# A change to a kernel

A Trainium2 kernel in Tile. Each change is traced through the code before it is run; then its result is given, and at the end why.

## The inputs

From the reference program:

~~~python
D_MODEL = 1024
BATCH = 1
SEQ = 512
DEPTH = 1
N_META = 16
NORM_EPS = 1e-6
SSM_WIDTH = D_MODEL // 2
SSM_GROUP = 16
SSM_GROUPS = SSM_WIDTH // SSM_GROUP
SSM_STATE = 64
ML_WIDTH = D_MODEL
ML_HEADS = 4
ML_HEAD_DIM = ML_WIDTH // ML_HEADS
ML_CHUNK = 64
ML_CONV = 4
ML_QKV_BLOCK = 4
PEER_HEADS = 8
PEER_NKEYS = 128
PEER_EXPERTS = PEER_NKEYS * PEER_NKEYS
PEER_TOPK = 16
PEER_QDIM = 256
PEER_HALF = PEER_QDIM // 2
PEER_TOKEN_BLOCK = 256
IN_COLS = SSM_WIDTH + 2 * ML_WIDTH + 2 * D_MODEL
kernel_name = "hybrid_s5_mlstm_peer_block"
~~~

The reference program's inputs, by name, type and shape:

~~~text
x: float32 [1, 512, 1024]
meta_tokens: float32 [16, 1024]
norm1_g: float32 [1, 1024]
w_in: float32 [1, 1024, 4608]
ssm_a_re: float32 [1, 32, 64]
ssm_a_im: float32 [1, 32, 64]
ssm_log_dt: float32 [1, 32]
ssm_b_re: float32 [1, 32, 64, 16]
ssm_b_im: float32 [1, 32, 64, 16]
ssm_c_re: float32 [1, 32, 16, 64]
ssm_c_im: float32 [1, 32, 16, 64]
ssm_d: float32 [1, 512]
ssm_w_glu: float32 [1, 512, 512]
ssm_b_glu: float32 [1, 512]
w_ssm_out: float32 [1, 512, 1024]
ml_conv_w: float32 [1, 4, 1024]
ml_conv_b: float32 [1, 1024]
ml_wq: float32 [1, 256, 4, 4]
ml_wk: float32 [1, 256, 4, 4]
ml_wv: float32 [1, 256, 4, 4]
ml_w_if: float32 [1, 3072, 8]
ml_b_if: float32 [1, 8]
ml_norm_g: float32 [1, 1024]
ml_skip: float32 [1, 1024]
w_ml_out: float32 [1, 1024, 1024]
w_out: float32 [1, 1024, 1024]
norm2_g: float32 [1, 1024]
peer_w_q: float32 [1, 1024, 2048]
peer_sub_keys: float32 [1, 8, 2, 128, 128]
peer_u: float32 [1, 16384, 1024]
peer_v: float32 [1, 16384, 1024]
final_norm_g: float32 [1024]
~~~

## The kernel

This version passes the check below. Parts that the changes do not touch are left out, as marked.

~~~python
import math
from contextlib import ExitStack
import numpy as np
import concourse.bass as bass
import concourse.tile as tile
from concourse import mybir
from concourse.masks import make_identity
from concourse._compat import with_exitstack
F32 = mybir.dt.float32
F32R = mybir.dt.float32r
BF16 = mybir.dt.bfloat16
F16 = mybir.dt.float16
I32 = mybir.dt.int32
U32 = mybir.dt.uint32
AF = mybir.ActivationFunctionType
OP = mybir.AluOpType
AX = mybir.AxisListType
PSUM = bass.MemoryType.PSUM
DRAM = bass.MemoryType.DRAM
P = 128
D = 1024
NK = D // P
NM = 16
S = 512
T = NM + S
NT = S // P
# ... lines 27 to 34 left out
DH = 256
PH = 8
NKEY = 128
TOPK = 16
NSEG = 2 * PH
NEG = -3.0e38
CNT = [TOPK // (a + 1) for a in range(TOPK)]
NCAND = sum(CNT)
TB = 32
MS = TB
# ... lines 45 to 49 left out
def f32(ap):
    return ap.bitcast(F32)
@with_exitstack
def tile_hybrid_block(ctx: ExitStack, tc: tile.TileContext, a: dict, out: bass.AP, dbg: dict | None = None):
    nc = tc.nc
    V, A, PE, GP, SY = nc.vector, nc.scalar, nc.tensor, nc.gpsimd, nc.sync
    def dump(name, ap):
        if dbg is not None and name in dbg:
            SY.dma_start(dbg[name], ap)
    cst = ctx.enter_context(tc.tile_pool(name="cst", bufs=1))
    dram = ctx.enter_context(tc.tile_pool(name="dram", bufs=1, space=DRAM))
    ident = cst.tile([P, P], F32, name="ident")
    make_identity(nc, ident)
    def split(hi, lo, src, eng=V):
        A.activation(hi, src, AF.Copy)
        return eng.tensor_tensor(lo, src, f32(hi), op=OP.subtract)
    def mm3(ps, lh, ll, rh, rl, first, last, pin=None):
        i_ = PE.matmul(ps, lh, rh, start=first, stop=False)
# ... lines 68 to 70 left out
        return PE.matmul(ps, ll, rh, start=False, stop=last)
    def rsqrt(o, e, t, p, pin=lambda i_: i_):
        i_ = pin(V.tensor_scalar(o.bitcast(I32), e.bitcast(I32), -0.5, float(0x5f3759df), op0=OP.mult, op1=OP.add))
        pin(V.tensor_tensor(t, o, o, op=OP.mult))
        pin(V.tensor_tensor(t, t, e, op=OP.mult))
        pin(V.tensor_scalar(p, t, 0.375, -1.25, op0=OP.mult, op1=OP.add))
        pin(V.tensor_tensor(t, t, p, op=OP.mult))
        pin(V.scalar_tensor_tensor(o, t, 1.875, o, op0=OP.add, op1=OP.mult))
        pin(V.tensor_tensor(t, o, o, op=OP.mult))
        pin(V.scalar_tensor_tensor(t, t, -0.5, e, op0=OP.mult, op1=OP.mult))
        return i_, pin(V.scalar_tensor_tensor(o, t, 1.5, o, op0=OP.add, op1=OP.mult))
    def rsqrt_cols(pool, ms, n, tag, scale=1.0, more=None, pin=lambda i_: i_):
# ... lines 83 to 85 left out
        elif scale == 1.0:
            V.tensor_scalar(e, ms, EPS, None, op0=OP.add)
        else:
            V.tensor_scalar(e, ms, scale, EPS, op0=OP.mult, op1=OP.add)
        o = pool.tile([P, n], F32, name=f"{tag}o", tag=f"{tag}o")
        t = pool.tile([P, n], F32, name=f"{tag}t", tag=f"{tag}t")
        p = pool.tile([P, n], F32, name=f"{tag}p", tag=f"{tag}p")
        rsqrt(o, e, t, p, pin)
# ... lines 94 to 106 stand in the diff
    with es:
        lng = es.enter_context(tc.tile_pool(name="lng", bufs=1))
        wp = es.enter_context(tc.tile_pool(name="wp", bufs=2))
        sm = es.enter_context(tc.tile_pool(name="sm", bufs=1))
        ps = es.enter_context(tc.tile_pool(name="ps", bufs=4, space=PSUM))
        pt = es.enter_context(tc.tile_pool(name="pt", bufs=4, space=PSUM))
        phase = {}
        nblk = [0]
        NG = 20
# ... lines 116 to 125 left out
        def wload(src, name, nk=NK, eng=SY):
            raw = wp.tile([P, NK, P], F32, tag="wraw", name=f"{name}_w", bufs=2)
            eng.dma_start(raw[:, :nk] if len(src.shape) == 3 else raw.rearrange("p (b k) n -> p b k n", b=2), src)
            return raw
        def wblock(src, name, nk=NK, raw=None, on=None):
            if raw is None:
                raw = wload(src, name, nk)
            hi = wp.tile([P, NK, P], F32R, tag="whi", name=f"{name}_h")
            lo = wp.tile([P, NK, P], F32R, tag="wlo", name=f"{name}_l")
            nblk[0] += 1
# ... lines 136 to 144 stand in the diff
                mybir.DependencyClass.Sync, mybir.DependencyReason.SCHED_ONLY), reason="order")
            return ins
        def small(name, shape, src=None, eng=None, dt=F32):
            t = sm.tile(list(shape), dt, name=name)
            if src is not None:
                (eng or GP).dma_start(t, src)
            return t
# ... lines 152 to 160 stand in the diff
        wu = [None] * 4
        for k in range(0, NK, 2):
            SY.dma_start(xr[k // 4][:, k % 4:k % 4 + 2], a["xt"][k // 2])
            if k < 4:
                wu[k // 2] = wload(a["w_in"][k // 2], f"wu{k // 2}", eng=A)
        par = sm.tile([P, sum(n for _, n in PAR)], F32, name="par")
        SY.dma_start(par, a["par"])
        pv, o = {}, 0
# ... lines 169 to 177 left out
        GP.memset(bif, 0.0)
        for n in range(2):
            GP.dma_start(bif[H * n:H * (n + 1)], a["b_if"][:, n:n + 1])
        phase["pool"] = p5.enter_context(tc.tile_pool(name="p5", bufs=1))
        parb = half("parb", "pD0", (P, 4, NP_, CH))
        SY.dma_start(parb.rearrange("p x q c -> p (x q c)"), a["parb"])
        b_r, b_i, c_r, c_i = (parb[:, n] for n in range(4))
        wif = half("wif", "pBr", (P, 3, NK, 4, 8))
        SY.dma_start(wif.rearrange("p n k d g -> p (n k d g)"), a["w_if"])
# ... lines 187 to 189 left out
        GP.memset(bmask, 1.0)
        GP.affine_select(bmask, bmask, pattern=[[-4, 32], [0, 4]], compare_op=OP.is_ge, fill=0.0, base=0,
                         channel_multiplier=1)
        GP.affine_select(bmask, bmask, pattern=[[4, 32], [0, 4]], compare_op=OP.is_ge, fill=0.0, base=3,
                         channel_multiplier=-1)
        def blockdiag(o, w, b0, nb, eng=GP):
            sh = [P, nb, 32, 4]
            tt(o.rearrange("p b (n d) -> p b n d", d=4), w[:, b0:b0 + nb].unsqueeze(2).to_broadcast(sh),
               bmask.unsqueeze(1).to_broadcast(sh), OP.mult, eng)
        ion = s5p[:, 5].rearrange("p q c -> p (q c)")[:, :NC_]
        GP.iota(ion, pattern=[[1, NC_]], base=0, channel_multiplier=0, allow_small_or_imprecise_dtypes=True)
        ones = small("ones", (P, 1))
        GP.memset(ones, 1.0)
        xnh = [xnp.tile([P, 4, T], F32R, tag="xn", name=f"xnh{j}") for j in range(2)]
        xnl = [xnp.tile([P, 4, T], F32R, tag="xn", name=f"xnl{j}") for j in range(2)]
        wu0 = [wp.tile([P, NK, P], F32R, tag=f"w{x}", name=f"wu0_{x[0]}") for x in ("hi", "lo")]
        nblk[0] += 1
# ... lines 207 to 209 left out
        for k in range(NK):
            x_, h_, l_ = (x[k // 4][:, k % 4] for x in (xr, xnh, xnl))
            xhs = A.activation(h_, x_, AF.Copy, scale=g1[:, k:k + 1])
            later(xhs, ahead)
            ahead = xhs
            V.scalar_tensor_tensor(l_, x_, g1[:, k:k + 1], f32(h_), op0=OP.mult, op1=OP.subtract)
            if k < 2:
                h = slice(4 * k, 4 * k + 4)
                ahead = later(A.activation(wu0[0][:, h], wu[0][:, h], AF.Copy), xhs)
                tt(wu0[1][:, h], wu[0][:, h], f32(wu0[0][:, h]), OP.subtract)
            elif k == NK - 1:
                wu[0] = wu0
                wu[1] = wblock(a["w_in"][1], "wu1", raw=wu[1], on=xhs)
        sq = half("sqt", "mix0")
        for k in range(NK):
            o = sq[:, (0, 1, 2, 3)[k] if k < 2 else 2 + k % 2]
            later(A.activation(o, xr[k // 4][:, k % 4], AF.Square), xhs)
# ... lines 227 to 234 left out
        root = rsqrt_cols(sm, sums, len(CT), "n1", scale=1.0 / D)
        nts = [ptr(f"nt{n}", (P, 272)) for n in range(2)]
        nt = small("nt", (P, T))
        for n, c in enumerate(CT):
            m, o = c.stop - c.start, 272 * (n // 3)
            PE.matmul(nts[n // 3][:, c.start - o:c.stop - o], root[:m, n:n + 1].to_broadcast([m, P]), ident[:m, :m],
# ... lines 241 to 248 left out
        later(tt(ar, lam_r, dts, OP.mult), xsc)
        later(tt(th, lam_i, dts, OP.mult), xsc)
# ... lines 251 to 254 left out
        V.tensor_scalar(nn, nn, MAGIC, None, op0=OP.subtract)
# ... lines 256 to 265 left out
        sn, cs, rab = sp("sn"), sp("cs"), sp("rab")
# ... lines 267 to 276 left out
        def cmul(o_r, o_i, x_r, x_i, y_r, y_i, t, eng=V):
# ... lines 278 to 309 left out
        def proj(hi, lo, ps_, rhs, nk=NK):
# ... lines 311 to 336 left out
        V.tensor_reduce(wqk, wt4, axis=AX.X, op=OP.add)
# ... lines 338 to 348 left out
        V.tensor_scalar(r8, r8, float(L), None, op0=OP.mult)
# ... lines 350 to 353 left out
        V.tensor_scalar(nt_, nt_, MAGIC, None, op0=OP.subtract)
# ... lines 355 to 378 left out
        def xmproj(b):
# ... lines 380 to 382 left out
            hi, lo = wblock(a["w_in"][4 + b], f"wx{b}")
# ... lines 384 to 423 left out
        def gsgate(b, w=None):
            hi, lo = w or wblock(a["w_in"][20 + b], f"wgs{b}")
# ... lines 426 to 548 left out
        V.tensor_scalar(yt_, et_, 2.0, None, op0=OP.add)
# ... lines 550 to 555 left out
        V.scalar_tensor_tensor(zt_, zt_, 1.0, yt_, op0=OP.add, op1=OP.mult)
        V.tensor_scalar(xt_, xt_, 0.0, None, op0=OP.min)
# ... lines 558 to 568 left out
        V.tensor_tensor_scan(fl, rst, lf, 0.0, op0=OP.mult, op1=OP.add)
        V.tensor_tensor_scan(mr, lf, li, 0.0, op0=OP.add, op1=OP.max)
# ... lines 571 to 590 left out
        for b in range(4):
            if b % 2 == 0:
                wb2 = wblock(a["w_glu"][b:b + 2].rearrange("b p k n -> p b k n"), f"wglu{b}")
            hi, lo = (x[:, b % 2 * 4:b % 2 * 4 + 4] for x in wb2)
# ... lines 595 to 601 left out
        for b in range(NK):
            if b % 2 == 0:
                wb2 = wblock(a["w_ssm_out"][b:b + 2].rearrange("b p k n -> p b k n"), f"wso{b}")
            hi, lo = (x[:, b % 2 * 4:b % 2 * 4 + 4] for x in wb2)
# ... lines 606 to 609 left out
        def zproducts(h):
            ps_ = [(ptr, pmm)[i // 2](f"z{h}{i}", (P, DH)) for i in range(NT)]
            for kk in range(2):
                hi, lo = (x.rearrange("p (k c) n -> p k (c n)", c=2) for x in wblock(
# ... lines 614 to 692 left out
        GP.affine_select(cmask, cmask, pattern=[[1, P]], compare_op=OP.is_ge, fill=-1.0e30, base=0,
                         channel_multiplier=-1)
        gm = [half(f"gm{j}", f"xmt{j}", (P, 4, S)) for j in range(2)]
        def gmgate(b, on=None):
            hi, lo = wblock(a["w_in"][28 + b], f"wgm{b}")
# ... lines 698 to 725 left out
        for h in range(H):
# ... lines 727 to 747 left out
            hs = quart(f"hs{h}", (P, NT, DH))
# ... lines 749 to 784 left out
        for j in range(2):
            dump(f"ym{j}", xct[j])
# ... lines 787 to 793 left out
        for b in range(NK):
            hi, lo = wblock(a["w_ml_out"][b], f"wmo{b}")
            p = pmm(f"mo{b}")
            proj(hi, lo, p, lambda k: [x[k // 4][:, k % 4] for x in (ymh, yml)])
# ... lines 798 to 801 left out
            split(mxh[b // 4][:, b % 4], mxl[b // 4][:, b % 4], mb)
        for j in range(2):
            dump(f"mix{j}", mix[j])
        def wout(c, slots):
            got = []
            for n in range(2):
                th = half(f"woh{c}{n}", slots[2 * n], (P, 4, 512), F32R)
                tl = half(f"wol{c}{n}", slots[2 * n + 1], (P, 4, 512), F32R)
                for m in range(2):
                    raw = wp.tile([P, 2, 512], F32, tag="wraw", name=f"wo{c}{n}{m}", bufs=2)
                    SY.dma_start(raw, a["w_out"][c, 2 * n + m])
                    split(th[:, 2 * m:2 * m + 2], tl[:, 2 * m:2 * m + 2], raw, V)
                got += [(th[:, k], tl[:, k]) for k in range(4)]
            return got
        xs, low = [], [None]
        x12, x3q = half("x12", "mix1", (P, 2, D)), half("x3q", "xmt1", (P, 2, D))
        sqj = x3q[:, 1]
        for i in range(NT):
            t = (x0, x12[:, 0], x12[:, 1], x3q[:, 0])[i]
            later(A.dma_start(t, a["x"][i * P:(i + 1) * P, :]), xhs)
            xs.append(t)
        g2, ss2 = None, []
        for c, slots in ((0, ("pA1", "pB0", "mix0", "xmt0")), (1, ("xct0", "xct1", "pA0", "pB1"))):
            wo = wout(c, slots)
            if c == 1:
                g2 = wp.tile([P, D], F32, tag="wraw", name="g2", bufs=2)
                A.dma_start(g2, a["g2"].to_broadcast([P, D]))
                xh = [xnp.tile([P, 4, S], F32R, tag="xn", name=f"x2h{j}") for j in range(2)]
                xl = [xnp.tile([P, 4, S], F32R, tag="xn", name=f"x2l{j}") for j in range(2)]
                wq = [wblock(a["w_q"][s_], f"wq{s_}") for s_ in range(2)]
                qp = []
            def turned_(i, xn):
                first = None
                for j in range(2):
                    p = ptr(f"x2t{i}{j}", (P, 4, P))
                    for k in range(4):
                        i_ = PE.transpose(p[:, k], xn[:, (4 * j + k) * P:(4 * j + k + 1) * P], ident)
                        if i > 1 and not first:
                            tc.keep_in_program_order(i_)
                        first = first or i_
                    low[0] = split(xh[j][:, :, i * P:(i + 1) * P], xl[j][:, :, i * P:(i + 1) * P], p)
            def query(s_, n):
                t = slice(n * S // 2, (n + 1) * S // 2)
                if n == 0:
                    qp.append(pmm(f"q{s_}"))
                proj(*wq[s_], qp[s_][:, t], lambda k: [x[k // 4][:, k % 4, t] for x in (xh, xl)])
                A.copy(qt01[:, s_, t], qp[s_][:, t])
            waiting = []
            for i in range(NT):
                p = pmm(f"wo{i}{c}")
                for k in range(NK):
                    lh, ll = (x[k // 4][:, k % 4, i * P:(i + 1) * P] for x in (mxh, mxl))
                    mm3(p, lh, ll, *wo[k], k == 0, k == NK - 1)
                cc = slice(c * 512, (c + 1) * 512)
                tt(xs[i][:, cc], p, xs[i][:, cc], OP.add)
                if c == 0:
                    ss2.append(sm.tile([P, 2], F32, name=f"ss2{i}"))
                A.activation(sqj[:, cc], xs[i][:, cc], AF.Square, scale=1.0 / math.sqrt(D), accum_out=ss2[i][:, c:c + 1])
                if c == 0:
                    continue
                A.dma_start(h2d[i * P:(i + 1) * P], xs[i])
                rstd = rsqrt_cols(sm, ss2[i][:, 0:1], 1, "n2", more=ss2[i][:, 1:2],
                                  pin=(lambda i_: later(i_, low[0])) if i == 2 else lambda i_: i_)
                if i == 1:
                    xn12, xn3 = half("xn12", "pA1", (P, 2, D)), half("xn3", "pB0", (P, 2, D))
                xn = (xn12[:, 0], xn12[:, 1], xn3[:, 0])[i - 1] if i else x0
                V.scalar_tensor_tensor(xn, xs[i], rstd, g2, op0=OP.mult, op1=OP.mult)
                if i == NT - 1:
                    A.dma_start(xsd, xn[P - MS:])
                waiting.append((i, xn))
                if i < 2:
                    turned_(*waiting.pop())
            if c:
                for s_ in range(2):
                    query(s_, 0)
                    turned_(*waiting.pop(0))
                for s_ in range(2):
# ... lines 879 to 886 stand in the diff
    SD = NTD * P
# ... lines 888 to 898 stand in the diff
        eng.tensor_tensor(o, x, y, op=op)
    es = ExitStack()
    with es:
# ... lines 902 to 908 stand in the diff
        def inorder(ins):
            if loop[0]:
                tc.keep_in_program_order(ins)
            return ins
        clock = [0.0]
        def load(j, eng):
            raw = up.tile([P, NK, P], F32, tag="uraw", name=f"u{j}", bufs=3)
            SY.dma_start(raw, a["ut"][j])
            hi = up.tile([P, NK, P], F32R, tag="uhi", name=f"uh{j}", bufs=3)
# ... lines 918 to 924 stand in the diff
            clock[0] += (k1 - k0) * 0.48
            for k in range(k0, k1):
                mm3(p, hi[:, k], lo[:, k], xh[k // 4][:, k % 4, P:P + SDH], xl[k // 4][:, k % 4, P:P + SDH],
                    k == 0, k == NK - 1)
            if k1 == NK:
                acts[j] = up.tile([P, SDH], F32, tag="act", name=f"act{j}", bufs=RA + 3)
                A.activation(acts[j], p, AF.Gelu_apprx_tanh)
                if j in SP_:
                    SY.dma_start(ad[SP_.index(j)], acts.pop(j))
        e0 = pool.tile([P, P], I32, name="e0")
        w0 = pool.tile([P, P], F32, name="w0")
        hsl = pool.tile([P, P], F32, name="hsl")
        xsi = pool.tile([P, NSIDE], I32, name="xsi")
        hsi = pool.tile([P, NSIDE], F32, name="hsi")
        xrep = qt01.rearrange("p a s -> p (a s)")
        pace = []
        rows = {}
        def after(ins, on):
            if on is not None:
                tc.add_manual_dep(ins.ins, on.ins.name, mybir.DependencyInfo(
                    mybir.DependencyClass.Sync, mybir.DependencyReason.SCHED_ONLY), reason="pace of the gathers")
        def fetch(s_, t):
            rows[s_], c = t, s_ % P
            return GP.indirect_dma_start(out=t, out_offset=None, in_=a["u"] if s_ < P else a["v"],
                                         in_offset=bass.IndirectOffsetOnAxis(ap=e0[:, c:c + 1], axis=0))
        def use(s_, jk):
            g, c = rows.pop(s_), s_ % P
            if s_ < P:
                i_ = V.scalar_tensor_tensor(jk, g, 1.0, x0, op0=OP.mult, op1=OP.mult, accum_out=hsl[:, c:c + 1])
                if s_ == P - 1:
                    inorder(i_)
                    A.activation(hsl, hsl, AF.Gelu_apprx_tanh)
                    i_ = V.tensor_tensor(w0, w0, hsl, op=OP.mult)
            elif c == 0:
                i_ = V.tensor_scalar(ac0, g, w0[:, 0:1], None, op0=OP.mult)
            else:
                i_ = V.scalar_tensor_tensor(ac0, g, w0[:, c:c + 1], ac0, op0=OP.mult, op1=OP.add)
            return i_
        rp = ExitStack()
        rm = rp.enter_context(tc.tile_pool(name="rm", bufs=1, reuse_waits="tile"))
        mp = rp.enter_context(tc.tile_pool(name="mp", bufs=2, space=PSUM))
        pw = rp.enter_context(tc.tile_pool(name="pw", bufs=2, reuse_waits="tile"))
        rq = ExitStack()
        rw = rq.enter_context(tc.tile_pool(name="rq", bufs=2, reuse_waits="tile"))
        sv = [rm.tile([P, PH, 2, TOPK], F32, name=f"sv{i}") for i in range(NT)]
        si = [rm.tile([P, PH, 2, TOPK], U32, name=f"si{i}") for i in range(NT)]
        iot = rm.tile([P, P], F32, name="iot")
# ... lines 972 to 984 stand in the diff
            x = [sum(CNT[:r]) if n == 0 else CNT[r - 1] if r else 0 for r in range(TOPK)]
            while r < (8, TOPK)[n]:
                e = r + 1
                while e < TOPK and x[e] == x[r]:
                    e += 1
                GP.memset(rk[:, n, r:e], float(x[r]))
                r = e
        V.tensor_copy(rk[:, 2], iot[:, :TOPK].unsqueeze(2).to_broadcast([P, TOPK, PH]))
        V.tensor_scalar(rk[:, 0, 8:], rk[:, 2, 8:], float(sum(CNT[:8]) - 8), None, op0=OP.add)
        def top16(vals, idx, src, tmp):
            V.max(vals[:, 0:8], src)
            V.max_index(idx[:, 0:8], vals[:, 0:8], src)
            V.match_replace(tmp, in_to_replace=vals[:, 0:8], in_values=src, imm_value=NEG)
            V.max(vals[:, 8:16], tmp)
# ... lines 999 to 1005 stand in the diff
            else:
                raw = rw.tile([P, NK, P], F32, tag="qraw", name=f"wq{s_}")
# ... lines 1008 to 1014 stand in the diff
                qt = rw.tile([P, S], F32, tag="qt", name=f"qt{s_}")
                A.copy(qt, p)
            sc = mp.tile([P, NT, P], F32, tag="sc", name=f"sc{s_}")
            for i in range(NT):
                PE.matmul(sc[:, i], qt[:, i * P:(i + 1) * P], keys[:, s_], start=True, stop=True)
            for i in ((1, 0, 2, 3) if s_ % 2 else range(NT)):
                tmp = rw.tile([P, P], F32, tag="tk", name=f"tk{s_}{i}")
                top16(sv[i][:, s_ // 2, s_ % 2], si[i][:, s_ // 2, s_ % 2], sc[:, i], tmp)
        prs = {}
# ... lines 1024 to 1034 stand in the diff
            w = prs[i][2].rearrange("p (h k) -> p h k", h=PH)[:, hs]
            cand = pw.tile([P, nh, NCAND], F32, tag="cand", name=f"cand{n_}", bufs=1)
            v = sv[i][:, hs]
            o = r = 0
            while r < TOPK:
                if CNT[r] > 1:
                    n, sh = CNT[r], [P, nh, CNT[r]]
                    tt(cand[:, :, o:o + n], v[:, :, 0, r:r + 1].to_broadcast(sh), v[:, :, 1, :n], OP.add)
                    r += 1
                else:
                    n, sh = TOPK - r, [P, nh, TOPK - r]
                    tt(cand[:, :, o:o + n], v[:, :, 0, r:], v[:, :, 1, 0:1].to_broadcast(sh), OP.add)
                    r = TOPK
                o += n
            ky, d = (pw.tile([P, 2, TOPK, nh], F16, tag=t, name=f"{t}{n_}", bufs=1) for t in ("rky", "rkd"))
            V.tensor_copy(ky, si[i][:, hs].rearrange("p h n r -> p n r h"))
            V.tensor_copy(d[:, :, 0], ky[:, :, 0])
            tt(d[:, :, 1:], ky[:, :, 1:], ky[:, :, :TOPK - 1], OP.subtract)
            yield 2.2
            ci = pw.tile([P, nh, TOPK], U32, tag="ci", name=f"ci{n_}", bufs=1)
            for h in range(nh):
                tmp = pw.tile([P, NCAND], F32, tag="tkc", name=f"tkc{n_}{h}", bufs=1)
                top16(cs[:, h], ci[:, h], cand[:, h], tmp)
                yield 1.3
            sh = [P, TOPK, TOPK, nh]
            cf, cb = (pw.tile([P, TOPK, nh], F16, tag=t, name=f"{t}{n_}", bufs=1) for t in ("cf", "cb"))
            V.tensor_copy(cf, ci.rearrange("p h k -> p k h"))
            ge = pw.tile(sh, F16, tag="ge", name=f"ge{n_}", bufs=1)
            m = pw.tile([P, 3] + sh[1:], F16, tag="m", name=f"m{n_}", bufs=1)
            def each(x):
                return x[:, :, :nh].unsqueeze(2).to_broadcast(sh)
            def total(x):
                r = TOPK // 2
# ... lines 1068 to 1070 left out
            tt(ge, cf.unsqueeze(1).to_broadcast(sh), each(rk[:, 0]), OP.is_ge)
            tt(m[:, 0], ge, each(d[:, 0]), OP.mult)
            yield 1.3 * nh / 4
            tt(m[:, 1], ge, each(rk[:, 1]), OP.mult)
            total(m[:, 0:2].rearrange("p x r k h -> p x r (k h)"))
            yield 2.0 * nh / 4
            tt(cb, cf, m[:, 1, 0], OP.subtract)
            tt(ge, cb.unsqueeze(1).to_broadcast(sh), each(rk[:, 2]), OP.is_ge)
            tt(m[:, 2], ge, each(d[:, 1]), OP.mult)
            total(m[:, 2:3].rearrange("p x r k h -> p x r (k h)"))
            yield 2.2 * nh / 4
            k1, k2 = (m[:, x, 0].rearrange("p k h -> p h k") for x in ((0, 2) if i else (2, 0)))
            V.scalar_tensor_tensor(ef, k1, float(NKEY), k2, op0=OP.mult, op1=OP.add)
            sh = [P, nh, TOPK]
            tt(w, cs, cs[:, :, 0:1].to_broadcast(sh), OP.subtract)
            A.activation(w, w, AF.Exp)
            sm_ = pw.tile([P, nh], F32, tag="sm_", name=f"sm_{n_}")
            V.tensor_reduce(sm_, w, axis=AX.X, op=OP.add)
            V.reciprocal(sm_, sm_)
            tt(w, w, sm_.unsqueeze(2).to_broadcast(sh), OP.mult)
# ... lines 1091 to 1108 stand in the diff
            for r in range(P // MS):
                PE.matmul(p[MS * r:MS * (r + 1)], ident[:, P - MS:], er[:, r], start=True, stop=True)
            V.tensor_copy(xsi, p)
        def sided():
            A.activation(hsi, hsi, AF.Gelu_apprx_tanh)
            p = mp.tile([P, P // MS, NSIDE], F32, tag="tr", name="hsp")
            for r in range(P // MS):
                PE.matmul(p[P - MS:, r], ident[:, MS * r:MS * (r + 1)], hsi, start=True, stop=True)
            w = prs[NT - 1][2][P - MS:].rearrange("p (c r) -> p r c", r=P // MS)
            tt(w, w, p[P - MS:], OP.mult)
        def fetch_early(n, t):
            if n >= NSIDE:
                return fetch(n - NSIDE, t)
            rows["s", n] = t
            return GP.indirect_dma_start(out=t, out_offset=None, in_=a["u"],
                                         in_offset=bass.IndirectOffsetOnAxis(ap=xsi[:, n:n + 1], axis=0))
        def use_early(n, jk):
            if n >= NSIDE:
                return pinned(use(n - NSIDE, jk))
            pinned(V.scalar_tensor_tensor(jk, rows.pop(("s", n)), 1.0, xrep, op0=OP.mult, op1=OP.mult,
                                          accum_out=hsi[:, n:n + 1]))
            if n == NSIDE - 1:
                sided()
        def pinned(ins):
            before = [i for i in nc.cur_bb.bb.instructions[-600:] if i.engine == ins.ins.engine and i is not ins.ins]
            for i in before[-40:]:
# ... lines 1135 to 1141 stand in the diff
                    e["due"].pop(0)
# ... lines 1143 to 1192 stand in the diff
            nt_, dt = c_.stop - c_.start, BF16 if side else F16
            np_ = 3 if side else 2
            ef, w = prs[i][1].rearrange("p h k -> p (h k)"), prs[i][2]
            p = mp.tile([P, 2, P], F32, tag="tr", name=f"et{i}{c_.start}")
            PE.transpose(p[:, 0], ef, ident)
            PE.transpose(p[:, 1], w, ident)
            ei = rw.tile([P, 2, P], I32, tag="ei", name=f"ei{i}{c_.start}", bufs=1)[:, :, :nt_]
            V.tensor_copy(ei[:, 0], p[:, 0, c_])
            V.tensor_scalar(ei[:, 1], ei[:, 0], NKEY - 1, None, op0=OP.bitwise_and)
            V.tensor_scalar(ei[:, 0], ei[:, 0], 7, None, op0=OP.logical_shift_right)
            eb = rw.tile([P, 2, P], F16, tag="eb", name=f"eb{i}{c_.start}", bufs=1)[:, :, :nt_]
            V.tensor_copy(eb, ei)
            wt = rw.tile([P, 2, P], F32, tag="wt", name=f"wt{i}{c_.start}", bufs=1)[:, :, :nt_]
            wb = rw.tile([P, 2, P], F16, tag="wb", name=f"wb{i}{c_.start}", bufs=1)
            wb = wb.bitcast(dt).rearrange("p n t -> p (n t)")[:, :np_ * nt_].rearrange("p (n t) -> p n t", n=np_)
            V.tensor_scalar(wt[:, 0], p[:, 1, c_], 1.0 if side else GS, None, op0=OP.mult)
            for n in range(np_):
                V.tensor_copy(wb[:, n], wt[:, n % 2])
                if n < np_ - 1:
                    tt(wt[:, (n + 1) % 2], wt[:, n % 2], wb[:, n], OP.subtract)
            sh = [P, 4, P, 2]
            io_ = iob.unsqueeze(1).to_broadcast(sh)
            def each(x):
                return x.rearrange("p (a t) -> p a t", t=2).unsqueeze(2).to_broadcast(sh)
            for b in blocks:
                stg = rw.tile([P, NKEY, TB], F32, tag="stg", name=f"stg{i}{b}")
                for q in range(TB // 8):
                    c = slice((b - blocks[0]) * TB + q * 8, (b - blocks[0]) * TB + q * 8 + 8)
                    o1 = rw.tile(sh, dt, tag="o1", name=f"o1{i}{b}{q}")
                    o2 = rw.tile(sh, dt, tag="o2", name=f"o2{i}{b}{q}")
                    ow = rw.tile([P, 2] + sh[1:], dt, tag="ow", name=f"ow{i}{b}{q}")
# ... lines 1224 to 1226 left out
                    if side:
                        ow.append(rw.tile(sh, dt, tag="o1", name=f"o3{i}{b}{q}"))
                    for n in range(np_):
                        tt(ow[n], o2, each(wb[:, n, c]), OP.mult)
                    for h in range(2):
                        p = mp.tile([P, 4, P], F32, tag=("mm", "sc", "tr")[(2 * q + h) % 3], name=f"gp{i}{b}{q}{h}")
                        for t in range(4):
                            for n in range(np_):
                                a_, b_ = 2 * h + t // 2, t % 2
                                PE.matmul(p[:, t], o1[:, a_, :, b_], ow[n][:, a_, :, b_], start=n == 0, stop=n == np_ - 1)
                        t0 = 8 * q + 4 * h
                        A.activation(stg[:, :, t0:t0 + 4].rearrange("p j t -> p t j"), p, AF.Copy,
                                     scale=1.0 if side else 1.0 / GS)
                    clock[0] += 0.46 * np_
# ... lines 1241 to 1247 stand in the diff
                SY.dma_start(acts[j], ad[SP_.index(j)])
            else:
                hidden(j)
        todo = [(j, h) for j in SP_[:-LEFT] for h in range(4)]
# ... lines 1252 to 1258 stand in the diff
                beside()
            while todo and (ntodo - len(todo)) * whole < done[0] * ntodo:
                j, h = todo.pop(0)
# ... lines 1262 to 1299 stand in the diff
        beside(True)
        for j in range(RA):
            ready(j)
        rp.close()
        vp = es.enter_context(tc.tile_pool(name="vp", bufs=2, reuse_waits="tile"))
        acc = es.enter_context(tc.tile_pool(name="acc", bufs=1, space=PSUM))
        op_ = [acc.tile([P, D], F32, name=f"o{i}") for i in range(NTD)]
        ac0 = vp.tile([P, D], F32, name="ac0", bufs=1)
        ops = []
        def products(i, j, wh, wl, vh, vl, pin=None, halves=(0, 1)):
            s_ = slice(i * P, (i + 1) * P)
            for c in halves:
                cc = slice(c * 512, (c + 1) * 512)
                last = mm3(op_[i][:, cc], wh[:, s_], wl[:, s_], vh[:, cc], vl[:, cc], j == 0, j == NKEY - 1, pin)
            return last
        fin = es.enter_context(tc.tile_pool(name="fin", bufs=1, reuse_waits="tile"))
        gf = qt01.rearrange("p a s -> p (a s)")
        hr, sq = [None] * NT, [None] * NT
        cc = [slice(c * 512, (c + 1) * 512) for c in range(2)]
        jq = fin.tile([P, D // 2], BF16, name="jq")
        ss = fin.tile([P, 2, NT], F32, name="ss3")
        def added(i, c, eng=None):
            y, x = hr[i][:, cc[c]], op_[i - 1] if i else ac0
            if sq[i] is None:
                sq[i] = up.tile([P, D], F32, tag="vraw", name=f"sq3{i}", bufs=4)
            inorder(V.tensor_tensor(y, x[:, cc[c]], y, op=OP.add))
            tc.keep_in_program_order(
                A.activation(jq, y, AF.Square, scale=1.0 / math.sqrt(D), accum_out=ss[:, c, i:i + 1]))
            if eng is not None:
                i_ = eng.tensor_tensor(sq[i][:, cc[c]], y, gf[:, cc[c]], op=OP.mult)
                if eng is V:
                    inorder(i_)
        def roots(*of):
            i, n = of[0], len(of)
            r = rsqrt_cols(fin, ss[:, 0, i:i + n], n, f"n3{i}", more=ss[:, 1, i:i + n], pin=inorder)
            return [r[:, k:k + 1] for k in range(n)]
        def scaled(i, c, rs, eng, queue):
            o = hr[i][:, cc[c]]
            if eng is A:
                tc.keep_in_program_order(A.activation(o, sq[i][:, cc[c]], AF.Copy, scale=rs))
            else:
                inorder(V.scalar_tensor_tensor(o, o, rs, gf[:, cc[c]], op0=OP.mult, op1=OP.mult))
            queue.dma_start(out[i * P:(i + 1) * P, cc[c]], o)
        due = 0
        loop[0] = True
        for j in range(NKEY):
            if j + RA < NKEY:
# ... lines 1347 to 1358 stand in the diff
            inorder(V.tensor_tensor(w[:, :SDH].rearrange("p (b t) -> p b t", t=TB), gin[:, :SDH // TB, j % JB],
                                    acts.pop(j).rearrange("p (b t) -> p b t", t=TB), op=OP.mult))
            A.copy(w[:, SDH:], gin[:, SDH // TB, j % JB])
            wh = vp.tile([P, SD], F32R, tag="wh", name=f"wh{j}", bufs=3)
            wl = vp.tile([P, SD], F32R, tag="wl", name=f"wl{j}", bufs=3)
            A.activation(wh, w, AF.Copy)
            vh = vp.tile([P, D], F32R, tag="vhi", name=f"vh{j}", bufs=3)
            vl = vp.tile([P, D], F32R, tag="vlo", name=f"vl{j}", bufs=3)
            inorder(split(vh, vl, raw))
            upto = min(j + 1, NKEY - 6) * (2 * P - NEARLY) // (NKEY - 6)
            for last in (0, 1):
                while due < (upto if last else min(due + 1, upto)):
                    n = NEARLY + due
                    due += 1
                    fetch(n, vp.tile([P, D], F32, tag="gt", name=f"g{n}", bufs=7))
                    inorder(use(n, vp.tile([P, D], BF16, tag="jk", name=f"jk{n}", bufs=1)))
                    if not last:
                        break
                if not last:
                    inorder(V.tensor_tensor(wl, w, f32(wh), op=OP.subtract))
            ops.append((j, wh, wl, vh, vl))
            if j == NKEY - 6:
                after(SY.dma_start(gf, a["gf"].to_broadcast([P, D])), pace[NKEY - 10])
                for i in range(NT):
                    hr[i] = up.tile([P, NK, P], F32, tag=("uraw", "uraw", "uraw", "ulo")[i], name=f"hr{i}", bufs=3) \
                        .rearrange("p k n -> p (k n)")
                    after(SY.dma_start(hr[i], h2d[i * P:(i + 1) * P]), pace[NKEY - 10 + i])
            if j in (NKEY - 4, NKEY - 3):
                if sq[0] is None:
                    sq[0] = up.tile([P, D], F32, tag="ulo", name="sq30", bufs=3)
                added(0, j - (NKEY - 4), V if j == NKEY - 3 else None)
            if j < NKEY - LAST:
                for i in range(NTD):
                    last = products(i, *ops[j])
                pace.append(last)
            elif j == NKEY - 1:
                for i in range(NTD):
                    for c in range(2):
                        for n in range(NKEY - LAST, NKEY):
                            products(i, *ops[n], tc.keep_in_program_order if i or c else None, (c,))
        added(1, 0, V)
        added(1, 1, V)
        r0, r1 = roots(0, 1)
        scaled(1, 0, r1, A, SY)
        added(2, 0, V)
        scaled(1, 1, r1, A, SY)
        added(2, 1)
        scaled(0, 1, r0, A, SY)
        scaled(0, 0, r0, V, SY)
        added(3, 0, V)
        added(3, 1)
        r2, r3 = roots(2, 3)
        scaled(3, 1, r3, V, SY)
        scaled(3, 0, r3, A, A)
        scaled(2, 1, r2, V, SY)
        scaled(2, 0, r2, A, A)
def prepare(inputs):
# ... lines 1416 to 1420 left out
    def cols(v):
# ... lines 1422 to 1429 left out
    q = {"g1": cols(f["norm1_g"]), "a_re": pairs(f["ssm_a_re"][0]), "a_im": pairs(f["ssm_a_im"][0]),
# ... lines 1431 to 1433 left out
         "b_glu": cols(f["ssm_b_glu"][0]),
         "conv_w": f["ml_conv_w"][0].reshape(4, NK, P).transpose(2, 1, 0), "conv_b": cols(f["ml_conv_b"][0]),
         "mnorm_g": cols(f["ml_norm_g"][0]), "skip": cols(f["ml_skip"][0])}
    q["ssm_d"] = cols(f["ssm_d"])
# ... lines 1438 to 1449 left out
    d["g2"] = c(f["norm2_g"].reshape(1, D))
    d["w_q"] = blocks(f["peer_w_q"][0])
    d["keys"] = c(f["peer_sub_keys"][0].reshape(NSEG, NKEY, P).transpose(2, 0, 1))
    d["u"] = c(f["peer_u"][0].reshape(NKEY, NKEY, D).transpose(1, 0, 2).reshape(-1, D))
    d["ut"] = c(f["peer_u"][0].reshape(NKEY, NKEY, NK, P).transpose(1, 3, 2, 0))
# ... lines 1455 to 1469 left out
~~~

## The check

Each version is built for the chip and then run in the instruction-level simulator with its race detector on. The run must end, and the outputs must be finite and agree with the reference within bounds. A version can fail by a data race, a semaphore race, a deadlock, NaN or inf, wrong values, a read of memory that it has not written, or a refusal by the build. The simulator fills memory that was never written with NaN and refuses most reads of bytes that still belong to an earlier tile. Tile gives a tile its slot at its first write; tiles of one tag take their slots in the order in which the code first writes them, while other ready work may be reordered; a deadlock over slots is found when the kernel is built.

## Change 1, to the kernel above

~~~diff
--- before.py
+++ after.py
@@ -94,13 +94,12 @@
         return o
     h2d = dram.tile([S, D], F32, name="h2d")
     xsd = dram.tile([MS, D], F32, name="xsd")
-    gds = dram.tile([P // TB, P, NKEY, TB], F32, name="gds")
     x0 = cst.tile([P, D], F32, name="x0")
     qt01 = cst.tile([P, 2, S], F32, name="qt01")
     xnp = ctx.enter_context(tc.tile_pool(name="xnp", bufs=4))
-    xh, xl, blanks = front(tc, a, dbg, cst, dram, xnp, ident, h2d, xsd, gds, x0, qt01, dump, split, mm3, rsqrt, rsqrt_cols)
-    peer(tc, a, out, dbg, cst, dram, xh, xl, blanks, ident, h2d, xsd, gds, x0, qt01, dump, split, mm3, rsqrt_cols)
-def front(tc, a, dbg, cst, dram, xnp, ident, h2d, xsd, gds, x0, qt01, dump, split, mm3, rsqrt, rsqrt_cols):
+    xh, xl = front(tc, a, dbg, cst, dram, xnp, ident, h2d, xsd, x0, qt01, dump, split, mm3, rsqrt, rsqrt_cols)
+    peer(tc, a, out, dbg, cst, dram, xh, xl, ident, h2d, xsd, x0, qt01, dump, split, mm3, rsqrt_cols)
+def front(tc, a, dbg, cst, dram, xnp, ident, h2d, xsd, x0, qt01, dump, split, mm3, rsqrt, rsqrt_cols):
     nc = tc.nc
     V, A, PE, GP, SY = nc.vector, nc.scalar, nc.tensor, nc.gpsimd, nc.sync
     es = ExitStack()
@@ -136,9 +135,7 @@
             h_ = A.activation(hi[:, :nk], raw[:, :nk], AF.Copy)
             if on is not None:
                 highs.append(later(h_, on))
-            i_ = tt(lo[:, :nk], raw[:, :nk], f32(hi[:, :nk]), OP.subtract, GP if nblk[0] == 2 or nblk[0] > NG + 8 else V)
-            if nblk[0] > NG + 6 and blank:
-                blanks.append(later(SY.dma_start(blank.pop(0), zero.unsqueeze(1).to_broadcast([P, 2, D])), i_))
+            tt(lo[:, :nk], raw[:, :nk], f32(hi[:, :nk]), OP.subtract, GP if nblk[0] == 2 or nblk[0] > NG + 8 else V)
             return hi, lo
         def later(ins, on):
             tc.add_manual_dep(ins.ins, on.ins.name, mybir.DependencyInfo(
@@ -152,9 +149,6 @@
         def tt(o, x, y, op, eng=V):
             return eng.tensor_tensor(o, x, y, op=op)
         zero = qt01.rearrange("p a s -> p (a s)")
-        blanks = []
-        blank = [gds[b, 64 * n:64 * n + 64].rearrange("(q r) j t -> (q r j t)", q=64)
-                 .rearrange("(p c d) -> p c d", p=P, d=D) for b in range(P // TB) for n in range(2)]
         p5 = ExitStack()
         xr = [half(f"xr{j}", f"x{'cm'[j]}t0") for j in range(2)]
         g1 = small("g1", (P, NK), a["par"][:, :NK], A)
@@ -879,8 +873,8 @@
                     query(s_, 1)
         if dbg is not None and "h2" in dbg:
             SY.dma_start(dbg["h2"], h2d)
-    return xh, xl, blanks
-def peer(tc, a, out, dbg, cst, dram, xh, xl, blanks, ident, h2d, xsd, gds, x0, qt01, dump, split, mm3, rsqrt_cols):
+    return xh, xl
+def peer(tc, a, out, dbg, cst, dram, xh, xl, ident, h2d, xsd, x0, qt01, dump, split, mm3, rsqrt_cols):
     nc = tc.nc
     V, A, PE, GP, SY = nc.vector, nc.scalar, nc.tensor, nc.gpsimd, nc.sync
     NTD = NT - 1
@@ -888,11 +882,11 @@
     SDH = SD - MS
     JB = 8
     RA = 6
-    NSP = 102
+    NSP = 66
     SP_ = [j for j in range(NKEY) if j * NSP // NKEY != (j - 1) * NSP // NKEY]
-    NEARLY = 25
+    NEARLY = 20
     NSIDE = MS * P // P
-    LEFT = 10
+    LEFT = 9
     LAST = 3
     GS = 32768.0
     def tt(o, x, y, op, eng=V):
@@ -902,7 +896,7 @@
         pool = es.enter_context(tc.tile_pool(name="pp", bufs=1, reuse_waits="tile"))
         up = es.enter_context(tc.tile_pool(name="up", bufs=2, reuse_waits="tile"))
         hps = es.enter_context(tc.tile_pool(name="hps", bufs=2, space=PSUM))
-        gd = dram.tile([2 * P // TB, P, NKEY, TB], F32, name="gd")
+        gd = dram.tile([NTD * P // TB, P, NKEY, TB], F32, name="gd")
         ad = dram.tile([len(SP_), P, SDH], F32, name="ad")
         acts = {}
         loop = [False]
@@ -918,7 +912,7 @@
             lo = up.tile([P, NK, P], F32R, tag="ulo", name=f"ul{j}", bufs=3)
             inorder(split(hi, lo, raw, eng))
             return hi, lo
-        def hidden(j, k0=0, k1=NK, eng=V):
+        def hidden(j, k0=0, k1=NK, eng=GP):
             if k0 == 0:
                 acts[j] = *load(j, eng), hps.tile([P, SDH], F32, tag="h", name=f"h{j}")
             hi, lo, p = acts[j]
@@ -972,13 +966,6 @@
         GP.iota(iot, pattern=[[1, P]], base=0, channel_multiplier=0, allow_small_or_imprecise_dtypes=True)
         iob = rm.tile([P, P, 2], F16, name="iob")
         V.tensor_copy(iob, iot.unsqueeze(2).to_broadcast([P, P, 2]))
-        cpi = rm.tile([P, 2], I32, name="cpi")
-        GP.iota(cpi, pattern=[[0, 2]], base=0, channel_multiplier=1)
-        V.tensor_scalar(cpi[:, 0:1], cpi[:, 0:1], 5, 19, op0=OP.logical_shift_right, op1=OP.logical_shift_left)
-        V.tensor_scalar(cpi[:, 1:2], cpi[:, 1:2], TB - 1, None, op0=OP.bitwise_and)
-        cpf = rm.tile([P, 2], F32, name="cpf")
-        V.tensor_copy(cpf, cpi)
-        tt(cpf[:, 0:1], cpf[:, 0:1], cpf[:, 1:2], OP.add)
         rk = rm.tile([P, 3, TOPK, PH], F16, name="rk")
         for n in (0, 1):
             r = 0
@@ -999,7 +986,6 @@
             V.max_index(idx[:, 8:16], vals[:, 8:16], tmp)
         keys = rw.tile([P, NSEG, P], F32, name="keys", bufs=1)
         SY.dma_start(keys, a["keys"])
-        lows = []
         def scores(s_):
             if s_ < 2:
                 qt = qt01[:, s_]
@@ -1008,7 +994,7 @@
                 SY.dma_start(raw, a["w_q"][s_])
                 hi = rw.tile([P, NK, P], F32R, tag="qhi", name=f"wqh{s_}")
                 lo = rw.tile([P, NK, P], F32R, tag="qlo", name=f"wql{s_}")
-                lows.append(split(hi, lo, raw, GP))
+                split(hi, lo, raw, GP)
                 p = mp.tile([P, S], F32, tag="mm", name=f"q{s_}")
                 for k in range(NK):
                     mm3(p, hi[:, k], lo[:, k], xh[k // 4][:, k % 4], xl[k // 4][:, k % 4], k == 0, k == NK - 1)
@@ -1024,11 +1010,8 @@
         def pairs_of(i, h0=0, h1=PH):
             nh, hs, n_ = h1 - h0, slice(h0, h1), f"{i}{h0}"
             if h0 == 0:
-                prs[i] = [pw.tile([P, PH, TOPK], F32, tag=t, name=f"{t}{i}") for t in ("cs", "ef")]
-                prs[i].append(pool.tile([P, P], F32, name="gw1") if i == 1 else w0 if i == 0 else
-                              pw.tile([P, P], F32, tag="gw", name=f"gw{i}"))
-                if i == 1:
-                    prs[i].append(pool.tile([P, P], I32, name="ix1"))
+                prs[i] = [pw.tile([P, PH, TOPK], F32, tag=f"{t}{i}", name=f"{t}{i}", bufs=1) for t in ("cs", "ef")]
+                prs[i].append(pw.tile([P, P], F32, tag=f"gw{i}", name=f"gw{i}", bufs=1) if i else w0)
                 if i == NT - 1:
                     prs[i].append(pw.tile([P, P], F32, tag="er", name="er", bufs=1))
             cs, ef = (x[:, hs] for x in prs[i][:2])
@@ -1091,18 +1074,11 @@
             if i == NT - 1:
                 er = prs[i][3].rearrange("p (h k) -> p h k", h=PH)[:, hs]
                 V.scalar_tensor_tensor(er, k2, float(NKEY), k1, op0=OP.mult, op1=OP.add)
-            if i == 1:
-                ix = prs[i][3].rearrange("p (h k) -> p h k", h=PH)[:, hs]
-                V.tensor_scalar(ef, ef, float(TB), cpf[:, 0:1], op0=OP.mult, op1=OP.add)
-                V.tensor_copy(ix, ef)
-                cols.extend((prs[i][3], prs[i][2], c) for c in range(h0 * TOPK, h1 * TOPK))
             yield 2.0
-        cols = []
-        RB = 5
         NE = 7
-        C0 = 32
-        LAG = 16.0
-        early = dict(t=8.0, columns=0, due=[], got=0, used=0, may=0, jk=None, last=None)
+        EVERY = 4.5
+        LAG = 14.0
+        early = dict(t=0.0, due=[], got=0, used=0, may=0, jk=None)
         def spread():
             p = mp.tile([P, NSIDE], F32, tag="tr", name="xsp")
             er = prs[NT - 1][3].rearrange("p (c r) -> p r c", r=P // MS)
@@ -1135,7 +1111,7 @@
                 tc.add_manual_dep(ins.ins, i.name, mybir.DependencyInfo(
                     mybir.DependencyClass.NoSync, mybir.DependencyReason.DATA), reason="order")
         def beside(flush=False):
-            e, total = early, NSIDE + NEARLY
+            e = early
             while True:
                 t = 1e9 if flush else clock[0]
                 while e["due"] and e["due"][0] <= t:
@@ -1143,50 +1119,18 @@
                     use_early(e["used"], e["jk"])
                     done[0] += 1.3
                     e["used"] += 1
-                if e["t"] > t or not cols and e["got"] == total:
+                if e["got"] >= e["may"] or e["t"] > t or e["got"] - e["used"] >= NE:
                     break
-                n = min(RB, e["may"] - e["got"])
-                if n > 0 and (not cols or e["columns"] % 8 == 0 and e["got"] * 8 < (e["columns"] - C0) * RB):
-                    if e["got"] - e["used"] + n > NE:
-                        break
-                    for n in range(e["got"], e["got"] + n):
-                        k = n % NE
-                        if k < 4:
-                            r = up.tile([P, D], F32, tag="vraw", name=f"ge{n}", bufs=4)
-                        else:
-                            r = rw.tile([P, D], F32, tag=f"early{k}", name=f"ge{n}", bufs=1)
-                        e["last"] = tc.keep_in_program_order(fetch_early(n, r))
-                        e["t"] += 1.6
-                        e["due"].append(e["t"] + LAG + 3.0 * (n % RB))
-                        e["got"] += 1
-                elif cols:
-                    scatter(1)
-                    e["t"] += 2.2 if e["columns"] % TOPK else 5.0
+                n = e["got"]
+                k = n % NE
+                if k < 4:
+                    r = up.tile([P, D], F32, tag="vraw", name=f"ge{n}", bufs=4)
                 else:
-                    break
-        def scatter(n):
-            early["columns"] += len(cols[:n])
-            for ix, wt, c in cols[:n]:
-                i_ = GP.indirect_dma_start(out=gds.rearrange("b i j t -> (b i j t)").unsqueeze(1),
-                                           out_offset=bass.IndirectOffsetOnAxis(ap=ix[:, c:c + 1], axis=0),
-                                           in_=wt[:, c:c + 1], in_offset=None, compute_op=OP.add)
-                h = c // TOPK
-                if c % TOPK == 0:
-                    heads.append([])
-                for o in heads[h]:
-                    tc.declare_no_dep(i_.ins, o.ins, reason="columns of one head")
-                for o in heads[h - 1] if h else blanks:
-                    behind(i_, o)
-                heads[h].append(i_)
-                behind(i_, lows[-1])
-                if early["last"]:
-                    tc.add_manual_dep(i_.ins, early["last"].ins.name, mybir.DependencyInfo(
-                        mybir.DependencyClass.NoSync, mybir.DependencyReason.DATA), reason="order")
-            del cols[:n]
-        heads = []
-        def behind(ins, on):
-            tc.add_manual_dep(ins.ins, on.ins.name, mybir.DependencyInfo(
-                mybir.DependencyClass.Sync, mybir.DependencyReason.DATA), reason="gates added up")
+                    r = rw.tile([P, D], F32, tag=f"early{k}", name=f"ge{n}", bufs=1)
+                tc.keep_in_program_order(fetch_early(n, r))
+                e["due"].append(max(e["t"], clock[0]) + LAG)
+                e["t"] = max(e["t"], clock[0] - EVERY) + EVERY
+                e["got"] += 1
         def gates(i, others, blocks):
             side = i == NT - 1 and P // TB - 1 in blocks
             c_ = slice(blocks[0] * TB, (blocks[-1] + 1) * TB)
@@ -1241,7 +1185,7 @@
                     fill(1.35 + 0.68 * np_)
                     next(others, None)
                     next(others, None)
-                SY.dma_start(gd[(i - 2) * (P // TB) + b], stg)
+                SY.dma_start(gd[(i - 1) * (P // TB) + b], stg)
         def ready(j):
             if j in SP_:
                 acts[j] = up.tile([P, SDH], F32, tag="act", name=f"acl{j}", bufs=RA + 3)
@@ -1252,7 +1196,7 @@
         ntodo = len(todo)
         done = [0.0]
         paced = [False]
-        whole = 4 * 24 + 2 * 16 * 2.75 + (NEARLY + NSIDE) * 1.3 + 6
+        whole = 84 + 3 * 16 * 2.71 + 3 + NSIDE * 1.3
         def fill(us):
             done[0] += us
             if paced[0]:
@@ -1262,38 +1206,34 @@
                 hidden(j, 2 * h, 2 * h + 2)
         def filled(*of):
             for us in pairs_of(*of):
-                fill(us)
+                fill(0.79 * us)
                 yield
-        def beside_gates():
-            yield from filled(2)
         for s_ in range(NSEG):
             scores(s_)
             if s_ == 1:
                 for r in range(P // MS):
                     SY.dma_start(xrep[MS * r:MS * (r + 1)], xsd)
             if s_ == NSEG // 2:
-                for _ in filled(1, 0, PH // 2):
+                for _ in filled(3, 0, PH // 2):
                     pass
-            if s_ > NSEG - 4:
-                scatter(2)
         rq.close()
         rw = rp.enter_context(tc.tile_pool(name="rw", bufs=2, reuse_waits="tile"))
         paced[0] = True
-        for of in ((1, PH // 2, PH), (3,), (0,)):
+        for of in ((3, PH // 2, PH), (1,)):
             for _ in filled(*of):
                 pass
-            if of == (3,):
+            if of[0] == 3:
                 spread()
                 early["jk"] = rw.tile([P, D], BF16, name="jke", bufs=1)
-                early["may"] = NSIDE
-            if of == (0,):
-                V.tensor_copy(e0, prs[0][1].rearrange("p h k -> p (h k)"))
-                early["may"] = NSIDE + NEARLY
-        rest = beside_gates()
-        gates(3, rest, range(P // TB - 1))
-        gates(2, rest, range(P // TB))
+                early.update(may=NSIDE, t=clock[0])
+        gates(1, filled(2), range(P // TB))
+        gates(2, filled(0), range(P // TB))
+        V.tensor_copy(e0, prs[0][1].rearrange("p h k -> p (h k)"))
+        gates(3, iter(()), range(P // TB - 1))
         assert early["used"] >= NSIDE, early
-        gates(3, rest, [P // TB - 1])
+        gates(3, iter(()), [P // TB - 1])
+        EVERY = 1.8
+        early.update(may=NSIDE + NEARLY, t=clock[0])
         for j, h in todo + [(j, h) for j in SP_[-LEFT:] for h in range(4)]:
             hidden(j, 2 * h, 2 * h + 2)
             beside()
@@ -1347,12 +1287,8 @@
                 ready(j + RA)
             if j % JB == 0:
                 gin = vp.tile([P, SD // TB, JB, TB], F32, tag="gin", name=f"gi{j}")
-                nb = P // TB
-                i_ = SY.dma_start(gin[:, :nb], gds[:, :, j:j + JB].rearrange("b i j t -> i b j t"))
-                for o in heads[-1]:
-                    behind(i_, o)
-                tc.keep_in_program_order(i_)
-                SY.dma_start(gin[:, nb:], gd[:, :, j:j + JB].rearrange("b i j t -> i b j t"))
+                tc.keep_in_program_order(
+                    SY.dma_start(gin, gd[:, :, j:j + JB].rearrange("b i j t -> i b j t")))
             w = vp.tile([P, SD], F32, tag="w", name=f"w{j}", bufs=3)
             raw = up.tile([P, D], F32, tag="vraw", name=f"v{j}", bufs=4)
             SY.dma_start(raw, a["v"][j * P:(j + 1) * P])
~~~

### Trace

1. The hunks in order.
   - `gds` is dropped from DRAM and from both signatures, and `blanks` from the returns.
   - `wblock` loses the zero-fill DMAs, and the `blank` list goes.
   - Constants: `NSP` 102→66, `NEARLY` 25→20, `LEFT` 10→9.
   - `gd` grows from 8 to 12 blocks.
   - `hidden` defaults to `eng=GP`.
   - `cpi`, `cpf` and `lows` go.
   - In `pairs_of`, `cs`, `ef` and `gw` get one tag per `i` with `bufs=1`. `gw1` and `ix1` leave pool `pp`.
   - The scatter is removed and `beside` is re-paced.
   - `gates` writes `gd[(i - 1) * 4 + b]`.
   - `whole`, the `filled` factor and the order of the phases change.
   - `gin` is loaded by one DMA.

2. Names. Every printed use of `gds`, `blanks`, `cols`, `heads`, `behind`, `lows` and `cpf` is removed together. `zero` stays as a view. Whether left-out lines name any of them is not visible. `EVERY` is rebound in the same function scope in which `beside` finds it, so the later 1.8 is legal.

3. Indices of `gd`. `SD` = 384, so `gd` has 3·4 = 12 blocks. `gates(1)` writes 0–3, `gates(2)` 4–7, `gates(3, range(3))` 8–10 and the last call writes 11. `gin` is `[P, 12, 8, 32]` and reads all 12. Token block b of `w[:, :SDH]` takes blocks 0..10, and `A.copy` takes `gin[:, 11]`. The former layout had tile 1 in blocks 0–3, so the order is kept. Every block is written before the first `gin` load, and `gd` is a Tile tensor with tracked accesses.

4. Does `gates(1)` get expert indices in the right form? `ef` for i=1 is now `k1*128 + k2`, without the removed `*TB + cpf`. `gates` splits it by `NKEY - 1` and a shift of 7, as for tiles 2 and 3. It matches.

5. Is each generator exhausted before its results are read? A full `pairs_of` yields 1 + 8 + 4 = 13 times by the printed lines, so 14 `next` calls finish it. `gates(1, filled(2), range(4))` makes 4·4·2 = 32 calls, and `gates(2, filled(0), ...)` also makes 32. `prs[2]` is complete before `gates(2)`, and `prs[0]` before `V.tensor_copy(e0, ...)`. Tile 3 is finished before `spread()`.

6. Does `assert early["used"] >= NSIDE` hold? `NSIDE` = 32. The two halves of tile 3 give 0.79·14.9·2 = 23.5 of `done`, and each full tile gives 0.79·25.6 = 20.2. `todo` holds 57·4 = 228 pieces over `whole` = 258.7, each adding 0.96 to the clock. At `spread()` about 21 pieces are out, so the clock is near 20. The last side fetch is near 20 + 31·4.5 = 160 and is due near 174. By the end of `gates(3, range(3))` `done` is near 245, which gives 216 pieces (207) plus 44·0.92 = 40, a clock near 247. The assertion holds, and `sided()` has changed `w` before the side block is transposed. In flight are about 14/4.5, some 4 rows, below `NE` = 7.

7. The second early phase. `may` = 52. Fetch 32 reads `e0` column 0, which was written before `gates(3)`. On `beside(True)` each fetch is followed by its use on the next trip, and the loop stops at `got` = 52. In the main loop `upto` at j=0 is 236//122 = 1, at j=60 it is 61·236//122 = 118, and from j=121 on it is 236. So n runs 20..255, each once, and n=127 closes `hsl`. These counts agree.

8. `NSP` = 66. `SP_` has 66 members, `ad` has 66 blocks and the highest index is 65. j=126 is not a member and is computed at trip 120; j=127 is a member. At trip 122 `hr` takes `uraw` and `ulo` after the last `hidden`. Live `act` tiles stay near `RA` + 1 of 9. No cycle shows in the pinned orders, which all follow trace order.

9. `hidden` on GpSimd. `lo = raw - f32(hi)` has both inputs and its output in SBUF, and the PSUM tile is touched only by PE and ScalarE. The Trainium skill (GPSIMD Engine Reference) forbids PSUM operands, and an elementwise subtract is allowed, only slower. Tile places the waits. No fault.

10. SBUF space. The four sets have tags of their own, so the tags in `pw` grow. The peak is where `rw` of the second phase is open beside `rm`, `pw`, `up`, `pp`, `xnp` and `cst`. Bytes per partition:
   - `cst`: 512 + 4096 + 4096 = 8704.
   - `xnp`: slot size is that of the largest tile, 4·528·4 = 8448; ×4 = 33792.
   - `pp`: 3·512 + 2·128 = 1792.
   - `up`: `uraw`, `uhi`, `ulo` 9·4096 = 36864; `act` 9·1408 = 12672; `vraw` 16384; sum 65920.
   - `rm`: `sv` 4096, `si` 4096, `iot` 512, `iob` 512, `rk` 768; sum 9984.
   - `pw`: `cs0..3` 2048, `ef0..3` 2048, `gw1..3` 1536, `er` 512, `sm_` 64, `cand` 8·50·4 = 1600, `rky` and `rkd` 1024, `ci` 512, `tkc` 200 padded to 224, `cf` and `cb` 512, `ge` 4096, `m` 12288; sum 26464.
   - `rw`: `jke` 2048, `early4..6` 12288, `ei` 1024, `eb` 512, `wt` 1024, `wb` 512, `stg` 2·16384 = 32768, `o1` 4096, `o2` 4096, `ow` 8192; sum 66560.

   Total: 8704 + 33792 + 1792 + 65920 + 9984 + 26464 + 66560 = 213216.

11. Against the limit. The Trainium skill (SBUF) gives 224 KiB active less 16 KiB of descriptor scratch, about 208 KiB, that is 212992 bytes. The total exceeds it by 224 bytes. Before the change `pw` held 3072 for these three tags instead of 5632, while `pp` held 1024 more and `rm` 64 more, which makes 211744, with 1248 to spare. That agrees with the passing code. Could something in the sum be double-counted? `rq` is closed before `rw` opens, and its tags are not in the sum. `vp` and `fin` open after `rp.close()` and are not in it either. All summed pools are open at `gates`. Left-out lines could only add. The margin is thin and rests on the exact size of the carveout.

12. PSUM. `mp` has three tags ×2 = 6 banks and `hps` has 2, so 8. Later `acc` has 6 banks and `hps` 2. Unchanged.

13. Weighing. Dataflow, indices, generator counts and the assertion all close. The one place that does not close is the peak of `pw` with `rw`, at 213216 bytes against about 208 KiB. It would be met at build time, before any run. The forecast is a refusal for space, held with moderate confidence because the excess is only 224 bytes.

Verdict before the run: the build refuses it (chance of passing: 42 in 100).

### Result

The version was refused by the build.

~~~text
ValueError: Not enough space for pool "rw" with 65 kb per partition, max_allocated=0 in MemoryType.SB. There was 64.625 kb per partition left
  Pool allocated at kernel.py:1220
  line 1403, in kernel: tile_hybrid_block(tc, aps, out)
~~~

## Trying a fix

Steps 10 and 11 found it: the 65 kb of "rw" is step 10's 66560 bytes. The 64.625 kb left makes the shortfall 384 bytes, against 224 estimated. Only `ef` and `gw` outlive `pairs_of` in the printed lines, so `cs` can share two slots, freeing 1024.

~~~diff
--- before.py
+++ after.py
@@ -1011,5 +1011,6 @@
             nh, hs, n_ = h1 - h0, slice(h0, h1), f"{i}{h0}"
             if h0 == 0:
-                prs[i] = [pw.tile([P, PH, TOPK], F32, tag=f"{t}{i}", name=f"{t}{i}", bufs=1) for t in ("cs", "ef")]
+                prs[i] = [pw.tile([P, PH, TOPK], F32, tag="cs", name=f"cs{i}"),
+                          pw.tile([P, PH, TOPK], F32, tag=f"ef{i}", name=f"ef{i}", bufs=1)]
                 prs[i].append(pw.tile([P, P], F32, tag=f"gw{i}", name=f"gw{i}", bufs=1) if i else w0)
                 if i == NT - 1:
~~~

Four `cs` slots become two, so "rw" finds 65.625 kb for its 65 kb. The generators run for tiles 3, 1, 2, 0, each finished before the next starts, so tile 2 takes the slot of the finished tile 3 and no cycle arises. `ef` and `gw` keep their own slots. The remaining risk is a fault that the refusal hid, above all the GpSimd order in the main loop; the traced counts make that less likely. Chance of passing: 77 in 100.

The patched version passed the check.

The run confirms that the 1024 bytes freed make room for "rw", and that no later fault stops this version; it was not run on a chip. The patch cures the fault for the check. It gives up only separate `cs` slots, and `NE` stays 7. "Only `ef` and `gw` outlive `pairs_of`" is false: `er`, `prs[NT - 1][3]`, is read in `spread`. It keeps its own slot, so the patch is unaffected.

## Why change 1 failed

Pools open together must fit in one partition, so a pool that the change left alone can be refused because its neighbours grew; the rule comes from the message, the byte counts from the code. Before the change `cs`, `ef` and `gw` shared two slots per tag in `pw`. Net of what left `pp` and `rm`, the change adds 1472 bytes, where 1088 had been spare.

On a chip. The build refuses this version, so no program exists and nothing reaches a chip.

The trace in hindsight. Steps 10 and 11 decided it. Step 11 is false in two figures. "The total exceeds it by 224 bytes": the message gives 384. "with 1248 to spare": 384 against a growth of 1472 leaves 1088. Both err by the same 160 bytes, which the printed tiles do not account for; they may lie in left-out lines or in the reserve, and no run shows which. The patched version keeps the rest of the change and passes, which bears out what steps 3, 5 and 6 conclude on indices, generator counts and the `used` assertion.

To carry over. When a change makes a pool larger, for example by giving each iteration its own single-slot tag in place of a shared double-buffered tag, add up in bytes every pool open at the peak, since a later pool that was not touched can be the one that no longer fits.
